# A change to a kernel

A Trainium2 kernel in Tile. Each change is traced through the code before it is run; then its result is given, and at the end why.

## The reference

~~~python
import numpy as np
def setup_inputs():
    m, k, n = 4096, 4096, 4096
    return {
        "a": np.random.randn(m, k).astype(np.float32),
        "b": np.random.randn(k, n).astype(np.float32),
        "bias": np.random.randn(n).astype(np.float32),
    }
def reference(a: np.ndarray, b: np.ndarray, bias: np.ndarray) -> np.ndarray:
    return np.tanh(np.matmul(a, b) + bias)
import numpy as _np_drawn
_drawn = setup_inputs
def setup_inputs():
    _np_drawn.random.seed(43460892)
    return _drawn()
~~~

## The kernel

This version passes the check below.

~~~python
from contextlib import ExitStack
import concourse.bass as bass
import concourse.tile as tile
from concourse import mybir
from concourse._compat import with_exitstack
from concourse.bass import ds
P = 128
QP = 32
NB = 512
NCW = 2 * NB
T = 16
TB = 4
TP = T // 2
G = 2
WARM = 11
fp32 = mybir.dt.float32
fp16 = mybir.dt.float16
ADD = mybir.AluOpType.add
SUB = mybir.AluOpType.subtract
MUL = mybir.AluOpType.mult
TANH = mybir.ActivationFunctionType.Tanh
COPY = mybir.ActivationFunctionType.Copy
PRODUCTS = {
    0: ("m2", "s2", "b11"),
    2: ("m5", "s5", "b22"),
    4: ("m3", "a11", "d3"),
    5: ("m1", "s1", "d1"),
    6: ("m4", "a22", "d4"),
    8: ("m6", "s6", "e6"),
    10: ("m7", "s7", "e7"),
}
SLOTS = 7
QUADS = ("a11", "a12", "a21", "a22")
AQ1 = [f"{i}_{blk}" for blk in (2, 3) for i in ("d3", "d1", "d4", "e6")]
SPILL = (
    [f"e7_{blk}" for blk in range(4)],
    [f"{i}_1" for i in ("d3", "d1", "d4", "e6")],
)
LAND = [f"{i}_0" for i in ("d3", "d1", "d4", "e6")]
@with_exitstack
def kernel_body(
    ctx: ExitStack,
    tc: tile.TileContext,
    a: bass.AP,
    b: bass.AP,
    bias: bass.AP,
    out: bass.AP,
):
    nc = tc.nc
    M, K = a.shape
    K2, N = b.shape
    assert (M, K, K2, N) == (4096, 4096, 4096, 4096)
    NC = N // NCW
    NP = M // (2 * P)
    KQ = K // 4
    singles = ctx.enter_context(tc.tile_pool(name="singles", bufs=1))
    bops = ctx.enter_context(tc.tile_pool(name="bops", bufs=1))
    quads = ctx.enter_context(tc.tile_pool(name="quads", bufs=2))
    sums = ctx.enter_context(tc.tile_pool(name="sums", bufs=3))
    wide = ctx.enter_context(tc.tile_pool(name="wide", bufs=8))
    temps = ctx.enter_context(tc.tile_pool(name="temps", bufs=2))
    outs = ctx.enter_context(tc.tile_pool(name="outs", bufs=3))
    psum = ctx.enter_context(tc.tile_pool(name="psum", bufs=1, space=bass.MemoryType.PSUM))
    dram = ctx.enter_context(tc.tile_pool(name="dram", bufs=1, space=bass.MemoryType.DRAM))
    ctx.enter_context(tc.manual_schedule())
    def tt(out_, in0, in1, op):
        nc.vector.tensor_tensor(out=out_, in0=in0, in1=in1, op=op)
    zeros = singles.tile([P, NB], fp16, name="zeros")
    ident = singles.tile([P, P], fp16, name="ident")
    bias_bc = singles.tile([P, NCW], fp32, name="bias_bc")
    scratch = [dram.tile([P, 4, T, P], fp16, name=f"scratch_{i}") for i in range(NP)]
    def bank(n, s, what):
        two = items[n][2] is not None
        if what == "z":
            return banks[4 + 2 * (n % 2) + (s if two else 0)]
        return banks[(0 if what == "d" else 2) + (s if two else n % 2)]
    items = []
    for c in range(NC):
        order = list(range(NP)) if c % 2 == 0 else list(range(NP - 1, -1, -1))
        duo = tuple(order[:2])
        if c > 0:
            items += [(c, duo, 0, True), (c, duo, 1, True)]
        items += [(c, (i,), None, False) for i in order[2 if c else 2 * G:-2]]
        duo = tuple(reversed(order[-2:]))
        if c < NC - 1:
            items += [(c, duo, 0, False), (c, duo, 1, False)]
        else:
            items += [(c, (i,), None, False) for i in order[-2:]]
    early = {*range(2 * G + 1, NP - 2, 2), NP - 2, NP - 1}
    def again(n):
        return items[n][3]
    def stays(n):
        return n + 2 < len(items) and items[n + 2][3]
    def natural(n):
        c, pairs, part, _ = items[n]
        return not again(n) and (c == 0 or (c == 1 and pairs[0] not in early))
    def kept(n):
        c, pairs, part, _ = items[n]
        return natural(n) and (c == 1 or pairs[0] in early)
    nat, aset = {}, {}
    def load_nat(n, r):
        c, pairs, part, _ = items[n]
        for u in range(2):
            if part is None:
                if n == 0:
                    tl = bops.tile([P, 2, KQ], fp16, name="nat", tag=SPILL[1][2 * r + u])
                else:
                    tl = wide.tile([P, 2, KQ], fp16, name="nat", tag="wide")
                for q in (0, 2, 1, 3):
                    src = a[ds((2 * pairs[0] + r) * P + u * 2 * QP, 2 * QP), ds(q * KQ, KQ)]
                    nc.gpsimd.dma_start(
                        out=tl[ds(q * QP, QP), :, :],
                        in_=src.rearrange("(mb p) k -> p mb k", p=QP),
                    )
            else:
                tl = wide.tile([P, 4, 2, TP * QP], fp16, name="nat", tag="wide")
                for q in (0, 2, 1, 3):
                    for h in range(2):
                        k0 = q * KQ + h * T * QP + part * TP * QP
                        src = a[ds((2 * pairs[u] + r) * P, P), ds(k0, TP * QP)]
                        nc.gpsimd.dma_start(
                            out=tl[ds(q * QP, QP), :, h, :],
                            in_=src.rearrange("(mb p) k -> p mb k", p=QP),
                        )
            nat[n, r, u] = tl
    def quad(n, name):
        if name not in aset[n]:
            aset[n][name] = quads.tile([P, T, P], fp16, name=name, tag=name)
        return aset[n][name]
    def transpose(dst, src, h, t0):
        nt = src.shape[-1] // QP
        split = [(0, nt, "P mb (t x) -> P mb t x")]
        if h == 0 and t0 == 0:
            split = [(0, TB, "P mb (x t) -> P mb t x"), (TB, nt - TB, split[0][2])]
        for t, n, order in split:
            nc.vector.transpose(
                dst[:, ds(t, n), :].rearrange("P t (mb p) -> P mb t p", p=QP),
                src[:, :, ds(t * QP, n * QP)].rearrange(order, x=QP),
            )
    def turn(n, name, u):
        c, pairs, part, _ = items[n]
        r, h = int(name[1]) - 1, int(name[2]) - 1
        t0 = 0
        if part is None:
            src = nat[n, r, u][:, :, ds(h * T * QP, T * QP)]
            dst = quad(n, name)[:, :, ds(u * 2 * QP, 2 * QP)]
        else:
            t0 = part * TP
            src = nat[n, r, u][:, :, h, :]
            dst = quad(n, name)[:, ds(u * TP, TP), :]
        transpose(dst, src, h, t0)
    def stored(n, name):
        c, pairs, part, _ = items[n]
        i = QUADS.index(name)
        if part is None:
            return [(quad(n, name), scratch[pairs[0]][:, i, :, :])]
        return [
            (quad(n, name)[:, ds(s * TP, TP), :], scratch[p][:, i, ds(part * TP, TP), :])
            for s, p in enumerate(pairs)
        ]
    def keep(n, name):
        if kept(n):
            for here, there in stored(n, name):
                nc.sync.dma_start(out=there, in_=here)
    def fetch(n, name):
        for here, there in stored(n, name):
            nc.sync.dma_start(out=here, in_=there)
    def asum(n, name):
        s = aset[n]
        x, y = {
            "s2": ("a21", "a22"), "s5": ("a12", "a11"), "s1": ("a22", "a11"),
            "s6": ("a21", "a11"), "s7": ("a22", "a12"),
        }[name]
        over = {"s6": "a21", "s7": "a12"}.get(name)
        if over is None or stays(n):
            s[name] = sums.tile([P, T, P], fp16, name=name, tag="sum")
        else:
            s[name] = s[over]
        tt(s[name], s[x], s[y], SUB)
    bop, raw = {}, {}
    def new_bop(name, blk):
        bop[name, blk] = bops.tile([P, TB, NB], fp16, name=f"{name}_{blk}", tag=f"{name}_{blk}")
        return bop[name, blk]
    def load_b(dst, c, blk, h, j, t0=0, nt=TB):
        dx, dt = (1, QP) if h or blk else (TB, 1)
        off = b.offset + (h * T * QP + blk * TB * QP + t0 * dt) * N + c * NCW + j * NB
        if nt == 1:
            src = bass.AP(tensor=b.tensor, offset=off, ap=[[KQ * N, 4], [dx * N, QP], [1, NB]])
            nc.gpsimd.dma_start(out=dst[:, t0, :], in_=src)
            return
        for q in (0, 2, 1, 3):
            src = bass.AP(
                tensor=b.tensor, offset=off + q * KQ * N, ap=[[dx * N, QP], [dt * N, nt], [1, NB]]
            )
            nc.gpsimd.dma_start(out=dst[ds(q * QP, QP), ds(t0, nt), :], in_=src)
    def load_raw(name, c, blk):
        raw[name, blk] = wide.tile([P, TB, NB], fp16, name=name, tag="wide")
        load_b(raw[name, blk], c, blk, *((0, 1) if name == "b12" else (1, 0)))
    def load_op(name, c, blk):
        load_b(new_bop(name, blk), c, blk, *((0, 0) if name == "b11" else (1, 1)))
    def bsum(name, blk):
        x, y, op = {
            "d3": ("b12", "b22", ADD), "d1": ("b11", "b22", SUB), "d4": ("b11", "b21", ADD),
            "e6": ("b11", "b12", ADD), "e7": ("b21", "b22", ADD),
        }[name]
        x, y = (bop[i, blk] if (i, blk) in bop else raw[i, blk] for i in (x, y))
        tt(new_bop(name, blk), x, y, op)
    def load_bias(c):
        src = bias[ds(c * NCW, NCW)]
        nc.sync.dma_start(
            out=bias_bc, in_=bass.AP(tensor=src.tensor, offset=src.offset, ap=[[0, P], *src.ap])
        )
    state, asides = {}, {}
    def product(n, what, left, right):
        c, pairs, part, _ = items[n]
        for s, pair in enumerate(pairs):
            st = state.setdefault((n, s), {})
            where = {"m2": "z", "m5": "z", "m1": "z", "m7": "z", "m3": "c", "m4": "d", "m6": "v"}[what]
            st[where] = bank(n, s, where)
            ts_ = range(T) if part is None else range(TP)
            for i, t in enumerate(ts_):
                at = aset[n][left][:, t + s * TP, :]
                tb = t if part is None else part * TP + t
                bt = bop[right, tb // TB][:, tb % TB, :]
                nc.tensor.matmul(
                    st[where], at, bt,
                    start=what == "m2" and i == 0, stop=i == len(ts_) - 1,
                    skip_group_check=True,
                )
            after(n, s, what, st)
    def store(o, pair, r, c, j):
        nc.sync.dma_start(
            out=out[ds((2 * pair + r) * P, P), ds(c * NCW + j * NB, NB)], in_=o
        )
    def new_out():
        return outs.tile([P, NB], fp32, name="o", tag="o")
    def result(src, *where):
        o = new_out()
        nc.scalar.activation(o, src, TANH)
        store(o, *where)
    def after(n, s, what, st):
        c, pairs, part, _ = items[n]
        pair = pairs[s]
        first, last = part in (None, 0), part in (None, 1)
        if what == "m2":
            add21 = bias_bc[:, :NB] if first else asides[pair][0]
            add12 = bias_bc[:, NB:] if first else asides[pair][1]
            st["d"] = bank(n, s, "d")
            tt(st["d"], st["z"], add21, ADD)
            st["s"] = temps.tile([P, NB], fp32, name="s", tag="sc")
            tt(st["s"], st["z"], add12, SUB)
        elif what == "m5":
            st["c"] = bank(n, s, "c")
            tt(st["c"], st["z"], st["s"], SUB)
        elif what == "m3":
            if last:
                st["cs"] = temps.tile([P, NB], fp32, name="cs", tag="sc")
                nc.scalar.copy(st["cs"], st["c"])
                if not first:
                    tt(st["cs"], st["cs"], asides[pair][2], ADD)
                result(st["c"], pair, 0, c, 1)
            else:
                asides[pair] = [
                    tl[:, i]
                    for tl in (wide.tile([P, 2, NB], fp32, name="aside", tag="wide") for _ in range(2))
                    for i in range(2)
                ]
                nc.scalar.copy(asides[pair][1], st["c"])
        elif what == "m1":
            if last:
                st["v"] = bank(n, s, "v")
                tt(st["v"], st["cs"], st["z"], SUB)
            else:
                st["v"] = bank(n, s, "v")
                nc.scalar.activation(st["v"], st["z"], COPY, scale=-1.0)
        elif what == "m4":
            if last:
                st["ds"] = temps.tile([P, NB], fp32, name="ds", tag="ds")
                nc.scalar.copy(st["ds"], st["d"])
                if not first:
                    tt(st["ds"], st["ds"], asides[pair][3], ADD)
                result(st["d"], pair, 1, c, 0)
            else:
                nc.scalar.copy(asides[pair][0], st["d"])
        elif what == "m6":
            if last:
                result(st["v"], pair, 1, c, 1)
            else:
                nc.scalar.copy(asides[pair][2], st["v"])
        else:
            if last:
                o = new_out()
                tt(o, st["ds"], st["z"], SUB)
                nc.scalar.activation(o, o, TANH)
                store(o, pair, 0, c, 0)
            else:
                nc.scalar.activation(asides[pair][3], st["z"], COPY, scale=-1.0)
    work = {}
    def at_slot(slot, f, *args):
        work.setdefault(slot, []).append((f, args))
    def prepare(n):
        s0 = SLOTS * (n - 1)
        if again(n):
            at_slot(s0, lambda: aset[n].update((i, aset[n - 2][i]) for i in QUADS))
        elif natural(n):
            at_slot(s0 - 7, load_nat, n, 1)
            at_slot(s0 - 4, load_nat, n, 0)
            for name, at in (("a22", (0, 0)), ("a21", (2, 2)), ("a11", (3, 4)), ("a12", (5, 5))):
                for u in range(2):
                    at_slot(s0 + at[u], turn, n, name, u)
                at_slot(s0 + at[1], keep, n, name)
        else:
            for name, at in (("a22", 0), ("a21", 1), ("a11", 2), ("a12", 4)):
                at_slot(s0 + at, fetch, n, name)
        late = stays(n)
        at_slot(s0 + 4, asum, n, "s2")
        at_slot(s0 + 6, asum, n, "s5")
        at_slot(s0 + 9, asum, n, "s1")
        at_slot(s0 + (12 if late else 8), asum, n, "s6")
        at_slot(s0 + (15 if late else 13), asum, n, "s7")
    def change(c, part, n):
        s0 = SLOTS * n
        blks = (2 * part, 2 * part + 1)
        for i, blk in enumerate(blks):
            at_slot(s0 + 1, load_op, "b11", c, blk)
            at_slot(s0 + 3, load_op, "b22", c, blk)
            at_slot(s0 + (4 if part else -3), load_raw, "b12", c, blk)
            at_slot(s0 + (8 if part else -2), load_raw, "b21", c, blk)
            at_slot(s0 + 8 + i, bsum, "d3", blk)
            at_slot(s0 + 9 + i, bsum, "e6", blk)
            at_slot(s0 + 11 + i, bsum, "d1", blk)
            at_slot(s0 + 12 + i, bsum, "d4", blk)
            at_slot(s0 + 13 + i, bsum, "e7", blk)
    mb = {}
    def opening_b(names, blk, t0=0, nt=TB):
        for name in names:
            if t0 == 0:
                if name in ("b11", "b22"):
                    new_bop(name, blk)
                else:
                    raw[name, blk] = wide.tile([P, TB, NB], fp16, name=name, tag="wide")
            dst = bop[name, blk] if name in ("b11", "b22") else raw[name, blk]
            load_b(dst, 0, blk, int(name[1]) - 1, int(name[2]) - 1, t0, nt)
    def right(kt, j):
        h, t = divmod(kt, T)
        name = f"b{h + 1}{j + 1}"
        return (bop if h == j else raw)[name, t // TB][:, t % TB, :]
    def mm(m, j, kt, start=False, stop=False):
        h, t = divmod(kt, T)
        nc.tensor.matmul(
            mb[m % 4, j], aq[m, h][:, t, :], right(kt, j),
            start=start, stop=stop, skip_group_check=True,
        )
    def across(ms, k0, k1, fresh=False):
        for kt in range(k0, k1):
            for m in ms:
                for j in range(2):
                    mm(m, j, kt, fresh and kt == k0)
    def down(m, j, k0, k1, fresh=False, stop=False):
        for kt in range(k0, k1):
            mm(m, j, kt, fresh and kt == k0, stop and kt == k1 - 1)
    rows4 = [(m, j) for m in range(4) for j in range(2)]
    g0, g1 = range(4), range(4, 8)
    aq = {}
    for m in g0:
        for h in range(2):
            name = f"a{m % 2 + 1}{h + 1}"
            aq[m, h] = quads.tile([P, T, P], fp16, name=f"o{name}", tag=name)
    for i, (m, h) in enumerate((m, h) for m in g1 for h in range(2)):
        aq[m, h] = bops.tile([P, T, P], fp16, name="ao", tag=AQ1[i])
    spill = {}
    def new_spill(g):
        for i, tag in enumerate(SPILL[g]):
            tl = bops.tile([P, 2, NB], fp32, name="spill", tag=tag)
            for j in range(2):
                spill[4 * g + i, j] = tl[:, j]
    def put_aside(m, j):
        nc.scalar.copy(spill[m, j], mb[m % 4, j])
    def take_up(m, j, with_bias):
        if with_bias:
            tt(mb[m % 4, j], spill[m, j], bias_bc[:, ds(j * NB, NB)], ADD)
        else:
            nc.vector.tensor_copy(mb[m % 4, j], spill[m, j])
    landed = {}
    def land(key, m, k0, nk, tag, nrow=1):
        h, t0 = divmod(k0, T)
        pool = sums if tag == "sum" else bops
        tl = pool.tile([P, 4 * nrow, nk * QP], fp16, name="land", tag=tag)
        for q in (0, 2, 1, 3):
            src = a[ds(m * P, nrow * P), ds(q * KQ + h * T * QP + t0 * QP, nk * QP)]
            nc.gpsimd.dma_start(
                out=tl[ds(q * QP, QP)], in_=src.rearrange("(mb p) k -> p mb k", p=QP)
            )
        landed[key] = (tl, m, k0, nk)
    def turn_in(key, r=0):
        tl, m, k0, nk = landed[key]
        h, t0 = divmod(k0, T)
        transpose(aq[m + r, h][:, ds(t0, nk), :], tl[:, ds(4 * r, 4), :], h, t0)
    nc.vector.memset(zeros, 0.0)
    nc.vector.memset(ident, 1.0)
    def fill(n, w):
        ps = psum.tile([P, NB], fp32, name="warm", tag="ps_0")
        for i in range(n):
            nc.tensor.matmul(
                ps[:, ds(0, w)], zeros[:, :P], zeros[:, :w], start=i == 0, stop=i == n - 1
            )
    fill(WARM, NB)
    first = sums.tile([P, 4, 4, TB * QP], fp16, name="first", tag="sum")
    for m in g0:
        src = a[ds(m * P, P), :].rearrange("p (q k) -> p q k", q=4)[:, :, ds(0, TB * QP)]
        nc.gpsimd.dma_start(out=first[:, m], in_=src)
    nc.gpsimd.affine_select(
        out=ident, in_=ident, compare_op=mybir.AluOpType.is_equal, fill=0.0,
        base=0, pattern=[[-1, P]], channel_multiplier=1,
    )
    for t in range(TB):
        opening_b(("b11", "b12"), 0, t, 1)
    land("g1a0", 4, 0, TP, "sum", 2)
    land("g1a1", 6, 0, TP, "sum", 2)
    opening_b(("b11", "b12"), 1)
    for m in g0:
        land(("g0b", m), m, TB, T - TB, LAND[m])
    opening_b(("b11", "b12"), 2)
    opening_b(("b11", "b12"), 3)
    def turn_first(m, copy):
        tp = psum.tile([P, TB, P], fp16, name="tp", tag=f"ps_{4 + m}")
        for t in range(TB):
            nc.tensor.transpose(tp[:, t, :], first[:, m, :].rearrange("P q (x t) -> P t (q x)", t=TB)[:, t], ident)
        for t in range(0, TB, 2):
            copy(aq[m, 0][:, ds(t, 2), :], tp[:, ds(t, 2), :])
    def row(m):
        for j in range(2):
            i = 2 * m + j
            mb[m, j] = psum.tile([P, NB], fp32, name=f"ps_{i}", tag=f"ps_{i}")
        across((m,), 0, 1, True)
    new_spill(0)
    turn_first(0, nc.vector.tensor_copy)
    turn_first(1, nc.scalar.copy)
    row(0)
    turn_first(2, nc.vector.tensor_copy)
    row(1)
    turn_first(3, nc.scalar.copy)
    row(2)
    row(3)
    banks = [mb[i // 2, i % 2] for i in range(8)]
    for p in range(2):
        for r in range(2):
            turn_in(f"g1a{p}", r)
    across(g0, 1, 2)
    for m, j in rows4:
        down(m, j, 2, TB, stop=True)
        put_aside(m, j)
    land("g1b0", 4, TP, TP, "sum", 2)
    land("g1b1", 6, TP, TP, "sum", 2)
    new_spill(1)
    for m, j in rows4:
        down(4 + m, j, 0, TB, True)
    across(g1, TB, TP - 2)
    for m in g0:
        turn_in(("g0b", m))
    for m, j in rows4:
        down(4 + m, j, TP - 2, TP, stop=True)
        put_aside(4 + m, j)
        take_up(m, j, False)
    land(("g1c", 0), 4, T, T, "sum")
    for i in range(1, 4):
        land(("g1c", i), 4 + i, T, T, LAND[i - 1])
    for blk in range(4):
        opening_b(("b21", "b22"), blk)
    load_bias(0)
    land(("g0c", 0), 0, T, T, LAND[3])
    for m, j in rows4:
        down(m, j, TB, TP)
    across(g0, TP, T - 2)
    for p in range(2):
        for r in range(2):
            turn_in(f"g1b{p}", r)
    for m, j in rows4:
        down(m, j, T - 2, T, stop=True)
        put_aside(m, j)
        take_up(4 + m, j, True)
    rest = [outs, temps, outs, temps, outs, temps, temps]
    tags = ["o", "ds", "o", "ds", "o", "sc", "sc"]
    ended = [0]
    def end(m, j):
        i = ended[0] % len(rest)
        ended[0] += 1
        o = rest[i].tile([P, NB], fp32, name="o", tag=tags[i])
        nc.scalar.activation(o, mb[m % 4, j], TANH)
        store(o, m // 2, m % 2, 0, j)
    def second_visit(slot):
        if slot < -16:
            for m, j in rows4[2 * (slot + 20):][:2]:
                down(4 + m, j, TP, T)
        elif slot < -10:
            k0 = T + 2 * (slot + 16)
            across(g1, k0, k0 + 2)
        elif slot < -8:
            for m, j in rows4[4 * (slot + 10):][:4]:
                down(4 + m, j, 2 * T - TB, 2 * T, stop=True)
                end(4 + m, j)
                take_up(m, j, True)
        elif slot < 0:
            m, j = rows4[slot + 8]
            down(m, j, T, 2 * T, stop=True)
            end(m, j)
    for i in range(4):
        at_slot(-20 + i, turn_in, ("g1c", i))
        at_slot(-15 + i, turn_in, ("g0c", i))
    for i in range(1, 4):
        at_slot(-17, land, ("g0c", i), i, T, T, "sum")
    for slot, name, blk in (
        (-13, "d3", 0), (-12, "d1", 0), (-11, "d4", 0), (-11, "e6", 0), (-8, "e7", 0),
        (-8, "d3", 2), (-7, "d1", 2), (-6, "d4", 2), (-6, "e6", 2), (-5, "e7", 2),
        (-5, "d3", 3), (-4, "d1", 3), (-3, "d4", 3), (-2, "e6", 3), (-1, "e7", 3),
        (0, "d3", 1), (1, "d1", 1), (2, "d4", 1), (3, "e6", 1), (4, "e7", 1),
    ):
        at_slot(slot, bsum, name, blk)
    for n in range(len(items)):
        aset[n] = {}
        prepare(n)
    for c in range(1, NC):
        n = next(n for n in range(len(items)) if items[n][0] == c)
        change(c, 0, n - 2)
        change(c, 1, n - 1)
        at_slot(SLOTS * (n - 1) + 3, load_bias, c)
    for slot in range(-20, SLOTS * len(items) + 4):
        for f, args in work.get(slot, ()):
            f(*args)
        second_visit(slot)
        for pos, p in PRODUCTS.items():
            n, r = divmod(slot - pos, SLOTS)
            if r == 0 and 0 <= n < len(items):
                product(n, *p)
_INS = ['a', 'b', 'bias']
_OUTS = [((4096, 4096), 'float32')]
def kernel(**inputs):
    import numpy as _np
    import concourse.bacc as _bacc
    import concourse.tile as _tile
    from concourse import mybir as _mybir
    from concourse.bass_utils import run_bass_kernel_spmd as _run
    nc = _bacc.Bacc("TRN2", target_bir_lowering=False, num_devices=1)
    arrays, args = {}, []
    for name in _INS:
        a = _np.ascontiguousarray(inputs[name])
        if a.dtype.kind in "iu":
            a = a.astype(_np.int64)
        arrays[f"in_{name}_dram"] = a
        args.append(nc.dram_tensor(f"in_{name}_dram", a.shape, _mybir.dt.from_np(a.dtype), kind="ExternalInput").ap())
    for i, (shape, dtype) in enumerate(_OUTS):
        dt = _mybir.dt.from_np(_np.dtype(dtype))
        args.append(nc.dram_tensor(f"out_{i}_dram", shape, dt, kind="ExternalOutput").ap())
    with _tile.TileContext(nc) as tc:
        kernel_body(tc, *args)
    r = _run(nc, [arrays], core_ids=[0])
    got = tuple(r.results[0][f"out_{i}_dram"] for i in range(len(_OUTS)))
    return got[0]
~~~

## The check

Each version is built for the chip and then run in the instruction-level simulator with its race detector on. The run must end, and the outputs must be finite and agree with the reference within bounds. A version can fail by a data race, a semaphore race, a deadlock, NaN or inf, wrong values, a read of memory that it has not written, or a refusal by the build. The simulator fills memory that was never written with NaN and refuses most reads of bytes that still belong to an earlier tile. Tile gives a tile its slot at its first write; tiles of one tag take their slots in the order in which the code first writes them, while other ready work may be reordered; a deadlock over slots is found when the kernel is built. The race detector takes semaphore waits and drains, with what follows from them, as order. Queue order serves between TensorE's matmuls and transposes, except in the row-tile case below; on another engine it does not order a compute instruction's write after an earlier compute instruction's read, whatever the distance. It also counts as data races, when nothing orders them, two engines on one PSUM bank and 32-partition quadrant, reads included; two matmuls from different row tiles of one tiling mode into one bank and quadrant; and two Pool instructions in which different Q7 cores both read or both write the same 16 partitions, the cores being counted from each operand's start partition. A wait on an engine's compute instruction covers its earlier compute instructions. Most reads of SBUF or PSUM bytes last written under another tensor's name are refused, padding included.

## Change 1, to the kernel above

~~~diff
--- before.py
+++ after.py
@@ -31,7 +31,7 @@
 }
 SLOTS = 7
 QUADS = ("a11", "a12", "a21", "a22")
-AQ1 = [f"{i}_{blk}" for blk in (2, 3) for i in ("d3", "d1", "d4", "e6")]
+AQ1 = [[f"{i}_{blk}" for i in ("d3", "d1", "d4", "e6")] for blk in (2, 3)]
 SPILL = (
     [f"e7_{blk}" for blk in range(4)],
     [f"{i}_1" for i in ("d3", "d1", "d4", "e6")],
@@ -181,12 +181,12 @@
     def new_bop(name, blk):
         bop[name, blk] = bops.tile([P, TB, NB], fp16, name=f"{name}_{blk}", tag=f"{name}_{blk}")
         return bop[name, blk]
-    def load_b(dst, c, blk, h, j, t0=0, nt=TB):
+    def load_b(dst, c, blk, h, j, t0=0, nt=TB, one=None):
         dx, dt = (1, QP) if h or blk else (TB, 1)
         off = b.offset + (h * T * QP + blk * TB * QP + t0 * dt) * N + c * NCW + j * NB
         if nt == 1:
             src = bass.AP(tensor=b.tensor, offset=off, ap=[[KQ * N, 4], [dx * N, QP], [1, NB]])
-            nc.gpsimd.dma_start(out=dst[:, t0, :], in_=src)
+            (one or nc.gpsimd).dma_start(out=dst if one else dst[:, t0, :], in_=src)
             return
         for q in (0, 2, 1, 3):
             src = bass.AP(
@@ -305,7 +305,10 @@
         elif natural(n):
             at_slot(s0 - 7, load_nat, n, 1)
             at_slot(s0 - 4, load_nat, n, 0)
-            for name, at in (("a22", (0, 0)), ("a21", (2, 2)), ("a11", (3, 4)), ("a12", (5, 5))):
+            turns = (("a22", (0, 0)), ("a21", (2, 2)), ("a11", (3, 4)), ("a12", (5, 5)))
+            if n == 0:
+                turns = (("a21", (1, 1)), ("a22", (2, 2)), ("a11", (4, 4)), ("a12", (5, 5)))
+            for name, at in turns:
                 for u in range(2):
                     at_slot(s0 + at[u], turn, n, name, u)
                 at_slot(s0 + at[1], keep, n, name)
@@ -313,7 +316,7 @@
             for name, at in (("a22", 0), ("a21", 1), ("a11", 2), ("a12", 4)):
                 at_slot(s0 + at, fetch, n, name)
         late = stays(n)
-        at_slot(s0 + 4, asum, n, "s2")
+        at_slot(s0 + (4 if n else 3), asum, n, "s2")
         at_slot(s0 + 6, asum, n, "s5")
         at_slot(s0 + 9, asum, n, "s1")
         at_slot(s0 + (12 if late else 8), asum, n, "s6")
@@ -326,11 +329,12 @@
             at_slot(s0 + 3, load_op, "b22", c, blk)
             at_slot(s0 + (4 if part else -3), load_raw, "b12", c, blk)
             at_slot(s0 + (8 if part else -2), load_raw, "b21", c, blk)
-            at_slot(s0 + 8 + i, bsum, "d3", blk)
-            at_slot(s0 + 9 + i, bsum, "e6", blk)
-            at_slot(s0 + 11 + i, bsum, "d1", blk)
-            at_slot(s0 + 12 + i, bsum, "d4", blk)
-            at_slot(s0 + 13 + i, bsum, "e7", blk)
+            s1 = s0 + 2 * part + i
+            at_slot(s1 + 8, bsum, "d3", blk)
+            at_slot(s1 + 9, bsum, "e6", blk)
+            at_slot(s1 + 11, bsum, "d1", blk)
+            at_slot(s1 + 12, bsum, "d4", blk)
+            at_slot(s1 + 13, bsum, "e7", blk)
     mb = {}
     def opening_b(names, blk, t0=0, nt=TB):
         for name in names:
@@ -360,14 +364,17 @@
         for kt in range(k0, k1):
             mm(m, j, kt, fresh and kt == k0, stop and kt == k1 - 1)
     rows4 = [(m, j) for m in range(4) for j in range(2)]
+    swapped = [(m, j) for m in (1, 0, 3, 2) for j in range(2)]
+    H1 = (2, 0, 1, 3)
     g0, g1 = range(4), range(4, 8)
     aq = {}
     for m in g0:
         for h in range(2):
             name = f"a{m % 2 + 1}{h + 1}"
             aq[m, h] = quads.tile([P, T, P], fp16, name=f"o{name}", tag=name)
-    for i, (m, h) in enumerate((m, h) for m in g1 for h in range(2)):
-        aq[m, h] = bops.tile([P, T, P], fp16, name="ao", tag=AQ1[i])
+    for m in g1:
+        for h in range(2):
+            aq[m, h] = bops.tile([P, T, P], fp16, name="ao", tag=AQ1[h][m - 4])
     spill = {}
     def new_spill(g):
         for i, tag in enumerate(SPILL[g]):
@@ -376,11 +383,8 @@
                 spill[4 * g + i, j] = tl[:, j]
     def put_aside(m, j):
         nc.scalar.copy(spill[m, j], mb[m % 4, j])
-    def take_up(m, j, with_bias):
-        if with_bias:
-            tt(mb[m % 4, j], spill[m, j], bias_bc[:, ds(j * NB, NB)], ADD)
-        else:
-            nc.vector.tensor_copy(mb[m % 4, j], spill[m, j])
+    def add_bias(m, j, to):
+        tt(to, spill[m, j], bias_bc[:, ds(j * NB, NB)], ADD)
     landed = {}
     def land(key, m, k0, nk, tag, nrow=1):
         h, t0 = divmod(k0, T)
@@ -413,15 +417,26 @@
         out=ident, in_=ident, compare_op=mybir.AluOpType.is_equal, fill=0.0,
         base=0, pattern=[[-1, P]], channel_multiplier=1,
     )
-    for t in range(TB):
+    early_b = [bops.tile([P, 2, NB], fp32, name="early_b", tag=SPILL[1][t]) for t in range(2)]
+    new_bop("b11", 0)
+    raw["b12", 0] = wide.tile([P, TB, NB], fp16, name="b12", tag="wide")
+    for t in range(2):
+        for j in range(2):
+            load_b(early_b[t][:, j], 0, 0, 0, j, t, 1, nc.sync)
+    for t in range(2):
+        nc.vector.tensor_copy(bop["b11", 0][:, t], early_b[t][:, 0])
+        nc.scalar.copy(raw["b12", 0][:, t], early_b[t][:, 1])
+    for t in range(2, TB):
         opening_b(("b11", "b12"), 0, t, 1)
     land("g1a0", 4, 0, TP, "sum", 2)
     land("g1a1", 6, 0, TP, "sum", 2)
     opening_b(("b11", "b12"), 1)
-    for m in g0:
-        land(("g0b", m), m, TB, T - TB, LAND[m])
+    land("g0b", 0, TB, TB, LAND[0], 4)
     opening_b(("b11", "b12"), 2)
+    land("g0x0", 0, TP, TP, LAND[1], 2)
+    land("g0x1", 2, TP, TP, LAND[2], 2)
     opening_b(("b11", "b12"), 3)
+    land("g1x0", 4, TP, TP, LAND[3], 2)
     def turn_first(m, copy):
         tp = psum.tile([P, TB, P], fp16, name="tp", tag=f"ps_{4 + m}")
         for t in range(TB):
@@ -433,6 +448,10 @@
             i = 2 * m + j
             mb[m, j] = psum.tile([P, NB], fp32, name=f"ps_{i}", tag=f"ps_{i}")
         across((m,), 0, 1, True)
+    def turn_pairs(key):
+        for p in range(2):
+            for r in range(2):
+                turn_in(f"{key}{p}", r)
     new_spill(0)
     turn_first(0, nc.vector.tensor_copy)
     turn_first(1, nc.scalar.copy)
@@ -443,42 +462,38 @@
     row(2)
     row(3)
     banks = [mb[i // 2, i % 2] for i in range(8)]
-    for p in range(2):
-        for r in range(2):
-            turn_in(f"g1a{p}", r)
+    turn_pairs("g1a")
     across(g0, 1, 2)
     for m, j in rows4:
         down(m, j, 2, TB, stop=True)
         put_aside(m, j)
-    land("g1b0", 4, TP, TP, "sum", 2)
-    land("g1b1", 6, TP, TP, "sum", 2)
+    land("g1x1", 6, TP, TP, "sum", 2)
+    land(("g1c", 0), 4, T, T, "sum")
+    land(("g1c", 1), 5, T, T, "sum")
     new_spill(1)
     for m, j in rows4:
         down(4 + m, j, 0, TB, True)
     across(g1, TB, TP - 2)
     for m in g0:
-        turn_in(("g0b", m))
+        turn_in("g0b", m)
     for m, j in rows4:
         down(4 + m, j, TP - 2, TP, stop=True)
         put_aside(4 + m, j)
-        take_up(m, j, False)
-    land(("g1c", 0), 4, T, T, "sum")
-    for i in range(1, 4):
-        land(("g1c", i), 4 + i, T, T, LAND[i - 1])
-    for blk in range(4):
+        nc.vector.tensor_copy(mb[m, j], spill[m, j])
+    land(("g1c", 2), 6, T, T, LAND[0])
+    for m, j in rows4:
+        down(m, j, TB, TP)
+    turn_pairs("g0x")
+    land(("g1c", 3), 7, T, T, LAND[1])
+    for blk in H1:
         opening_b(("b21", "b22"), blk)
     load_bias(0)
-    land(("g0c", 0), 0, T, T, LAND[3])
-    for m, j in rows4:
-        down(m, j, TB, TP)
     across(g0, TP, T - 2)
-    for p in range(2):
-        for r in range(2):
-            turn_in(f"g1b{p}", r)
+    turn_pairs("g1x")
     for m, j in rows4:
         down(m, j, T - 2, T, stop=True)
         put_aside(m, j)
-        take_up(4 + m, j, True)
+        add_bias(4 + m, j, mb[m, j])
     rest = [outs, temps, outs, temps, outs, temps, temps]
     tags = ["o", "ds", "o", "ds", "o", "sc", "sc"]
     ended = [0]
@@ -493,27 +508,29 @@
             for m, j in rows4[2 * (slot + 20):][:2]:
                 down(4 + m, j, TP, T)
         elif slot < -10:
-            k0 = T + 2 * (slot + 16)
+            i = slot + 16
+            k0 = T + H1[i // 2] * TB + i % 2 * 2
             across(g1, k0, k0 + 2)
         elif slot < -8:
-            for m, j in rows4[4 * (slot + 10):][:4]:
+            for m, j in swapped[4 * (slot + 10):][:4]:
                 down(4 + m, j, 2 * T - TB, 2 * T, stop=True)
                 end(4 + m, j)
-                take_up(m, j, True)
+                nc.scalar.copy(mb[m, j], spill[m, j])
         elif slot < 0:
-            m, j = rows4[slot + 8]
+            m, j = swapped[slot + 8]
             down(m, j, T, 2 * T, stop=True)
             end(m, j)
-    for i in range(4):
+    for i, m in enumerate((1, 0, 3, 2)):
         at_slot(-20 + i, turn_in, ("g1c", i))
-        at_slot(-15 + i, turn_in, ("g0c", i))
-    for i in range(1, 4):
-        at_slot(-17, land, ("g0c", i), i, T, T, "sum")
+        at_slot(-17, land, ("g0c", m), m, T, T, LAND[3] if i == 3 else "sum")
+        at_slot((-10, -8, -7, -4)[i], turn_in, ("g0c", m))
+    for i, (m, j) in enumerate(rows4):
+        at_slot(-16 + i // 3, add_bias, m, j, spill[m, j])
     for slot, name, blk in (
-        (-13, "d3", 0), (-12, "d1", 0), (-11, "d4", 0), (-11, "e6", 0), (-8, "e7", 0),
-        (-8, "d3", 2), (-7, "d1", 2), (-6, "d4", 2), (-6, "e6", 2), (-5, "e7", 2),
-        (-5, "d3", 3), (-4, "d1", 3), (-3, "d4", 3), (-2, "e6", 3), (-1, "e7", 3),
-        (0, "d3", 1), (1, "d1", 1), (2, "d4", 1), (3, "e6", 1), (4, "e7", 1),
+        (-13, "d3", 2), (-13, "d1", 2), (-12, "d4", 2), (-12, "e6", 2),
+        (-11, "d3", 0), (-11, "d1", 0), (-11, "d4", 0), (-8, "d3", 3), (-7, "e7", 0),
+        (-6, "e6", 0), (-5, "e7", 2), (-3, "d1", 3), (-2, "d4", 3), (-1, "e6", 3),
+        (0, "d3", 1), (0, "e7", 3), (2, "d1", 1), (3, "d4", 1), (5, "e6", 1), (7, "e7", 1),
     ):
         at_slot(slot, bsum, name, blk)
     for n in range(len(items)):
~~~

### Trace

1. The hunks, in order.
   - `AQ1` becomes two lists, indexed by half and then row.
   - `load_b` gains `one`, an engine for a single-`t` load into a given fp32 tile.
   - For n = 0 the turns become a21, a22, a11, a12, and `s2` moves one slot earlier.
   - `change` shifts its bsums by 2 for part 1.
   - `swapped`, `H1` and `add_bias` are new; `take_up` goes.
   - `early_b` tiles on tags d3_1 and d1_1 bring in t = 0, 1 of b11 and b12 by `nc.sync`, then are cast.
   - The lands become g0b (d3_0), g0x0 (d1_0), g0x1 (d4_0), g1x0 (e6_0), g1x1 (sum), g1c (sum, sum, d3_0, d1_0) and g0c (sum three times, e6_0).
   - `second_visit` uses H1 and `swapped`; seeds come back by ScalarE copy.
   - The opening turn and bsum slots are re-timed.

2. AQ1. Half 0 takes d3_2, d1_2, d4_2, e6_2; half 1 takes the `_3` tags. The bsums `d3 2` and `d1 2` stand at -13. aq[4..7, 0] is last read by `down(4 + m, j, TP, T)` at -17. `d3 3` at -8 follows the last half-1 use of g1 at -9. These releases precede their successors.

3. early_b. Is the DMA legal on `nc.sync`? The source and the [P,2,NB] tile are both fp32, so nothing is cast; the Trainium skill ties casting DMAs to GpSimd. 2·512·4 = 4096 B equals 4·512·2, so the tags do not grow. Columns t = 0, 1 of bop b11 and raw b12 are written by the copies, and t = 2, 3 by `opening_b`, whose `t0 == 0` branch is not taken, so the tiles are not replaced. `new_spill(1)` reuses the tags after the casts. Every byte has a writer.

4. First-half coverage. g0 runs kt 0..4, 4..8, 8..14, 14..16. g0b lands [P,16,128], four blocks per row, and `turn_in("g0b", m)` takes blocks 4m..4m+3 into aq[m,0], t 4..7. g0x covers t 8..15 for rows 0..3, and g1x the same for rows 4..7. Each tile is 4 KiB. Nothing is left unwritten.

5. Second half. Slots -16..-11 give k0 = 24, 26, 16, 18, 20, 22, and slots -10, -9 do 28..31, so each kt is used once. `add_bias(4 + m, j, mb[m, j])` seeds g1 in the right bank. For g0, `add_bias(m, j, spill[m, j])` runs at -16..-14, in place, before the ScalarE copies at -10 and -9. The values agree with the old sum. In that loop, `end` reads a bank before the copy replaces it, and Tile orders both.

6. Quads for n = 0. a21 at -6 takes a half-0 tile, long free. a22 at -5 needs aq[1,1]; `swapped` ends row 1 at -7. a12 at -2 needs aq[0,1], done at -5. n = 1's a12 at 5 follows row 2 at -1. `s2` at -4 follows a21 and a22 and finds a sum slot freed by the g0c turn at -10.

7. The wide pool: eight buffers, filled by four b12 and four b21 tiles. `load_nat(1, 1)` at -7 needs two. b12_2 is released after `e6 2` at -12, and b12_0 after `e6 0`, printed at -6. The second load therefore depends on `e6 0` running. The passing code also had its second release at -6, but from `e6 2`. No cycle arises here if `e6 0` can run.

8. Tag e6_0, one buffer. Its chain is g1x0, then g0c, then the operand e6_0. The loop is `for i, m in enumerate((1, 0, 3, 2))`; at i = 3, m = 2 and `LAND[3] if i == 3` picks e6_0, landed at -17. Its turn is at `(-10, -8, -7, -4)[3]` = -4. The operand is made by `(-6, "e6", 0)`. Does the successor come before its predecessor's last read? At -6, `bsum("e6", 0)` makes the first write of bop e6_0, on `nc.vector`. The buffer still belongs to land g0c row 2, whose only reader is the VectorE transpose of -4. The successor is two slots ahead of the release it needs, on the same engine.

9. Could that resolve itself? The transpose needs the landed DMA of -17 and aq[2,1], both available by then, so only position holds it back. If it overtakes the blocked sum, the chain closes well. If VectorE keeps the printed order under `tc.manual_schedule()`, the sum waits for the transpose's release and the transpose is queued behind the sum. The Trainium skill calls the VectorE queue strict FIFO, so at run time nothing passes. The remaining freedom is the builder's: other ready work may be reordered, and the printed lines do not show whether manual scheduling allows it here.

10. The other LAND tags, for contrast. d3_0: g1c 2 is turned at -18, operand at -11. d1_0: g1c 3 is turned at -17, operand at -11. d4_0: g0x1 is turned in the opening, operand at -11. Only e6_0 is inverted. If it stalls, rows m = 2 at -2 and -1 lack aq[2,1], b12_0 is never released, and GpSimd's `load_nat(1, 1)` also stops.

11. Remaining bsums. `d3 1` at 0 follows nat(0,0,0)'s last turn at -2; `d4 1` at 3 and `e6 1` at 5 follow a22's turn at -5. Uses are at slots 4, 5, 6, 8, 10 for d3, d1, d4, e6, e7, and the last sums are at 0, 2, 3, 5, 7. In `change`, part 1's e7 is done at +16 and read by m7 at +24. The part-1 b21 tiles stay in wide until +23 counted from part 0, where free buffers still serve the load at +21. These close.

12. Weighing. Values, coverage, legality and bytes close. The one fault found is the slot cycle on e6_0: a VectorE write at -6 waiting on a VectorE read at -4. It holds if engine order is kept, and would be found at the build; it vanishes only if the builder lifts the transpose past the blocked sum. The forecast is a deadlock, with real doubt on that point.

Verdict before the run: it deadlocks (chance of passing: 37 in 100).

### Result

The version deadlocked.

~~~text
DeadlockException: Deadlock detected!
Tile e6_0_921 (needed by I-922, InstTensorTensor from kernel.py::67) is waiting for a slot of tag 'e6_0' (without tag= or offset=, a tile's tag is its name) of pool 'bops' (bufs=1); all of that tag's slots are held by land_643.
Tile nat_897 (needed by I-898, InstDMACopy from kernel.py::111) is waiting for a slot of tag 'wide' of pool 'wide' (bufs=8); all of that tag's slots are held by b12_141, b12_169, b12_204, b21_451, b21_461, b21_471, b21_481, nat_892.
If the tiles on a line above must be live at the same time, raise bufs= for their tag or give some of them another tag.
  line 571, in kernel: with _tile.TileContext(nc) as tc:
~~~

## Trying a fix

Step 8 found this: e6_0_921 is the sum `(-6, "e6", 0)`, and land_643 is the g0c row 2 tile turned at -4. The second line is step 7's dependency: nat_897 lacks a wide buffer until that sum releases b12_0. Row 1, turned at -10, should hold e6_0.

~~~diff
--- before.py
+++ after.py
@@ -523,5 +523,5 @@
     for i, m in enumerate((1, 0, 3, 2)):
         at_slot(-20 + i, turn_in, ("g1c", i))
-        at_slot(-17, land, ("g0c", m), m, T, T, LAND[3] if i == 3 else "sum")
+        at_slot(-17, land, ("g0c", m), m, T, T, LAND[3] if i == 0 else "sum")
         at_slot((-10, -8, -7, -4)[i], turn_in, ("g0c", m))
     for i, (m, j) in enumerate(rows4):
~~~

Row 1 leaves e6_0 at -10, before the sum at -6, so b12_0 can also be released. Rows 0, 3 and 2 now fill the three sum buffers and leave them at -8, -7 and -4, before `s2`, `s5` and `s1` of n = 0 at -4, -1 and 2. Tile sizes stay at 4 KiB. The remaining risk is a fault that the deadlock hid, such as a later wait in wide; the count made from the printed slots shows none. Chance of passing: 85 in 100.

The patched version passed the check.

The run confirms that this deadlock is gone and that none was hidden behind it; the patched version was not run on a chip. The patch cures the fault by changing which row lands in `e6_0`. It keeps the change's turn and sum slots and gives up no part of it, though the third `sum` buffer is now held until -4 instead of -7. Writing `e6 0` after row 2's turn at -4 is another place to mend, untested here.

## Why change 1 failed

The rule that decides the case is one slot per tag: with `bufs=1`, a successor must not be written before its predecessor's last read when both are on one engine and the build keeps their order. The single slot comes from the code. That the transpose had not been issued is read from the code and from the stall. Before the change, row 0 held `LAND[3]` and was turned at -15, ahead of `e6 0` at -11.

On a chip. The build stops while the instructions are being ordered, so no program exists and nothing reaches a chip.

The trace in hindsight. The forecast was right, and step 8 decided it. Step 9 left open whether the builder would lift the ready transpose past the blocked sum; the result settles that it did not. Step 7's condition, that no cycle arises if `e6 0` can run, agrees with the patched version passing. Step 10's contrast also holds: `d3_0`, `d1_0` and `d4_0` lose their landings before slot -11, and their tags needed no edit in the patched version.

To carry over. When a change re-times or reorders work whose tiles share a one-buffer tag, check for each tag that the last read of the earlier tile is written before the first write of the next, above all when both run on the same engine.
